# A change to a kernel

A Trainium2 kernel in Tile for eight cores. Each change is traced through the code before it is run; then its result is given, and at the end why.

## The inputs

From the reference program:

~~~python
D_MODEL = 1024
BATCH = 1
SEQ = 512
DEPTH = 2
GRID_W = 64
CTX_LEN = 256
N_MIXERS = 3
EPS = 1e-6
POOL_WINDOWS = (2, 4, 8, 16)
POOL_GROUPS = 4
POOL_GW = D_MODEL // POOL_GROUPS
HEAD_DIM = 128
N_HEADS = D_MODEL // HEAD_DIM
N_KV_HEADS = N_HEADS // 2
QKV_WIDTH = (N_HEADS + 2 * N_KV_HEADS) * HEAD_DIM
ROPE_BASE = 10000.0
Q_BLOCK = 128
CHUNK = 128
GMLP_HALF = 2 * D_MODEL
GMLP_GROUPS = 8
GMLP_GW = GMLP_HALF // GMLP_GROUPS
D_FF = 4 * D_MODEL
kernel_name = "hybrid_pool_gqa_gmlp_dit_block"
_drawn_inputs = setup_float32
def setup_float32(seed: int = 0) -> dict:
    key = jax.random.key(0)
    ks = jax.random.split(key, 24)
    f32 = jnp.float32
    D = D_MODEL
    nP, nA, nG = n_layers_of(0), n_layers_of(1), n_layers_of(2)
    def nrm(k, shape, s):
        return jax.random.normal(k, shape, f32) * s
    return {
        "x": nrm(ks[0], (BATCH, SEQ, D), 1.0),
        "c": nrm(ks[1], (BATCH, D), 1.0),
        "ctx": nrm(ks[2], (BATCH, CTX_LEN, D), 1.0),
        "c_ctx": nrm(ks[3], (D,), 1.0),
        "ada_w": nrm(ks[4], (DEPTH, D, 6 * D), 0.5 * D ** -0.5),
        "ada_b": nrm(ks[5], (DEPTH, 6 * D), 0.02),
        "norm_g": 1.0 + nrm(ks[6], (DEPTH, 2, D), 0.02),
        "mlp_w1": nrm(ks[7], (DEPTH, D, D_FF), D ** -0.5),
        "mlp_w2": nrm(ks[8], (DEPTH, D_FF, D), D_FF ** -0.5),
        "pool_w": nrm(ks[9], (nP, POOL_GROUPS, POOL_GW, POOL_GW), POOL_GW ** -0.5),
        "pool_scale": 1.0 + nrm(ks[10], (nP, D), 0.02),
        "attn_w_qkv": nrm(ks[11], (nA, D, QKV_WIDTH), D ** -0.5),
        "attn_w_o": nrm(ks[12], (nA, N_HEADS * HEAD_DIM, D), (N_HEADS * HEAD_DIM) ** -0.5),
        "attn_q_g": 1.0 + nrm(ks[13], (nA, HEAD_DIM), 0.02),
        "attn_k_g": 1.0 + nrm(ks[14], (nA, HEAD_DIM), 0.02),
        "gm_w_in": nrm(ks[15], (nG, D, 2 * GMLP_HALF), D ** -0.5),
        "gm_ln_g": 1.0 + nrm(ks[16], (nG, GMLP_HALF), 0.02),
        "gm_ln_b": nrm(ks[17], (nG, GMLP_HALF), 0.02),
        "gm_ws": nrm(ks[18], (nG, GMLP_GROUPS, CHUNK, CHUNK), CHUNK ** -0.5),
        "gm_bs": nrm(ks[19], (nG, GMLP_GROUPS, CHUNK), 0.02),
        "gm_w_out": nrm(ks[20], (nG, GMLP_HALF, D), GMLP_HALF ** -0.5),
        "final_g": 1.0 + nrm(ks[21], (D,), 0.02),
    }
def setup_float32(seed=0):
    import zlib
    import numpy as np
    out = dict(_drawn_inputs(seed))
    spreads = {}
    factors = {'ctx': 5.938,
     'norm_g': 4.136,
     'pool_scale': 8.0,
     'attn_q_g': 26.809,
     'attn_k_g': 28.134,
     'final_g': 7.471}
    for name, (base, spread) in spreads.items():
        noise = np.random.default_rng([zlib.crc32(name.encode()), seed]).standard_normal(out[name].shape)
        drawn = base * np.exp(spread * noise) if base else spread * noise
        out[name] = __import__('jax').numpy.asarray(drawn.astype(out[name].dtype))
    for name, factor in factors.items():
        out[name] = (out[name] * factor).astype(out[name].dtype)
    return out
def setup_inputs():
    return {k: jnp.asarray(v).astype(jnp.bfloat16) for k, v in setup_float32(0).items()}
~~~

## The kernel

This version passes the check below. Parts that the changes do not touch are left out, as marked.

~~~python
import numpy as np
import concourse.bass as bass
from concourse import mybir
from concourse.expressions import smax, smin
from concourse.masks import make_identity
F32 = mybir.dt.float32
BF16 = mybir.dt.bfloat16
F16 = mybir.dt.float16
ALU = mybir.AluOpType
ACT = mybir.ActivationFunctionType
AX = mybir.AxisListType
EPS = 1e-6
SEMS = 27
WINDOWS = (2, 4, 8, 16)
def input_shard_spec():
    X = ("core_a", "core_b", "hbm")
    return {
        "ada_w": (None, None, X),
        "ada_b": (None, X),
        "mlp_w1": (None, None, X),
        "mlp_w2": (None, X, None),
        "attn_w_o": (None, X, None),
    }
# ... lines 24 to 36 left out
def rope_table():
    pos = np.arange(512).reshape(8, 2, 32).transpose(1, 0, 2).reshape(-1)
    inv = 10000.0 ** (-np.arange(0, 64, 2, dtype=np.float64) / 64)
    ang_r, ang_c = inv[:, None] * (pos // 64)[None], inv[:, None] * (pos % 64)[None]
    cos = np.concatenate([np.cos(ang_r)] * 2 + [np.cos(ang_c)] * 2)
    sin = np.concatenate([np.sin(ang_r)] * 2 + [np.sin(ang_c)] * 2)
    rot = np.zeros((128, 128))
    for base in (0, 64):
        for i in range(32):
            rot[base + 32 + i, base + i] = -1.0
            rot[base + i, base + 32 + i] = 1.0
    return np.concatenate([cos, sin, rot], 1).astype(np.float16)
def kernel(tc, ins, outs):
# ... lines 50 to 59 left out
    ):
        VAR = (0, 0, 1)
        def psum(name):
            return pp.tile([128, 512], F32, name=name, tag="one")
        def psum2(name):
            return pp2.tile([128, 2, 512], F32, name=name, tag="two")
        def kt(ps, n):
            return ps[:, 0 : 8 * n].rearrange("p (k t) -> p k t", k=8)
        def const(shape, dt, name, tag=None):
            return cp.tile(shape, dt, name=name, **({"tag": tag} if tag else {}))
# ... lines 70 to 72 left out
        a_all = [const([128, 8, 8, 32], F16, f"a_all{s}") for s in range(3)]
        rcv = [const([128, 8, 256], BF16, f"rcv{s}") for s in range(3)]
        rcvo = [const([128, 8, 128], BF16, f"rcvo{t}") for t in range(4)]
        rcv1 = [const([128, 8, 128], BF16, f"rcv1{t}") for t in range(4)]
        fin = const([112, 8, 1024], BF16, "fin")
        finv = [fin[32 * t : 32 * t + 16] for t in range(4)]
        shared = [t[:] for t in (*mods, *m_all, *m1_all, *a_all, *rcv, *rcvo, *rcv1)] + finv
        adaw = [const([128, 8, 768], BF16, f"adaw{l}") for l in range(2)]
        w1 = [const([128, 8, 512], BF16, "w1_0", "wa")]
        w2 = [const([128, 4, 1024], BF16, "w2_0", "wb")]
        wqkv = const([128, 8, 3, 128], BF16, "wqkv")
        wo = const([128, 1024], BF16, "wo")
        rtab = const([128, 1152], F16, "rtab")
        poolw = const([128, 4, 2, 256], BF16, "poolw")
        idb = const([128, 128], BF16, "idb")
        idh = const([128, 128], F16, "idh")
        ones = const([128, 128], BF16, "ones")
        ones_h = const([128, 128], BF16, "ones_h")
        epst = const([128, 1], F32, "epst")
        S1 = const([16, 128], BF16, "S1")
# ... lines 93 to 95 left out
        ptab = const([128, 5, 96], F16, "ptab")
        def rsqrt_eps(dst, src):
            nc.scalar.activation(dst, src, ACT.Ln, bias=epst[:])
            nc.scalar.activation(dst, dst, ACT.Exp, scale=-0.5)
# ... lines 100 to 102 left out
        ):
            sems = list(cc.sems)
            def bcast(dst, src, **kw):
                sem = sems.pop(0)
                inc = cc.remote_dma_broadcast_einops(dst, src, remote_sem=sem, **kw)
                return lambda full: cc.wait_inc(sem, inc, acquire=[full])
            def gather(dst, src):
                bcast(dst[:].rearrange("p r k t -> p r (k t)"), src[:].rearrange("p k t -> p (k t)"),
                      repeat="R p f -> S p R f")(dst[:])
            def scatter(dst, src):
                bcast(dst[:], src[:].rearrange("p s d t -> p s (d t)"), rearrange="R p S f -> S p R f")(dst[:])
            def gate(t):
                nc.gpsimd.memset(t, 0.0)
            vecsrc = lambda ap: ap.rearrange("(a b) -> a b", b=128)
            adasrc = [ins["ada_w"][l, :, :].rearrange("(k p) n -> p k n", p=128) for l in range(2)]
            nc.sync.dma_start(out=S1[0:8, :], in_=vecsrc(ins["c"][0, :]))
            nc.scalar.dma_start(out=S1[8:16, :], in_=vecsrc(ins["c_ctx"][:]))
            nc.scalar.preload_act_table_set("natural_log_exp_and_others")
            for kk in range(3):
                nc.sync.dma_start(out=adaw[0][:, 2 * kk : 2 * kk + 2, :], in_=adasrc[0][:, 2 * kk : 2 * kk + 2, :])
            nc.scalar.dma_start(out=S2[0:12, :], in_=ins["ada_b"][:, :].rearrange("l (a b) -> (l a) b", b=128))
            nc.vector.memset(epst[:], EPS)
            nc.vector.memset(ones[:], 1.0 / 1024)
            nc.vector.memset(ones_h[:], 1.0 / 128)
# ... lines 127 to 136 left out
            pc = pp.tile([128, 16], BF16, name="pc", tag="one")
# ... lines 138 to 140 left out
            ex = wp.tile([128, 16], F32, name="ex")
# ... lines 142 to 146 left out
            sil = wp.tile([128, 16], F32, name="sil")
# ... lines 148 to 152 left out
            def ada_mm(l, ps, pieces):
                for q in pieces:
                    for j in range(6):
                        for k in (2 * q, 2 * q + 1):
                            nc.tensor.matmul(
                                ps[:, 24 * q + 4 * j : 24 * q + 4 * j + 4],
                                adaw[l][:, k, 128 * j : 128 * j + 128], s4[:, k, :],
                                start=k == 2 * q, stop=k == 2 * q + 1,
                            )
            def ada_out(l, ps):
                tmp = wp.tile([128, 6, 2], F32, name=f"mt{l}")
# ... lines 164 to 176 left out
            scr = wp.tile([128, 1024], BF16, name="scr")
            ssx = wp.tile([128, 1], F32, name="ssx")
            nc.scalar.activation(scr[:], xt[:], ACT.Square, scale=1.0 / 32, accum_out=ssx[:])
            rx = wp.tile([128, 1], F32, name="rx")
# ... lines 181 to 193 left out
            xn = wp.tile([128, 1024], F16, name="xn")
# ... lines 195 to 199 left out
            pv = pp.tile([128, 52], BF16, name="pv", tag="one")
# ... lines 201 to 209 left out
            for k in range(8):
# ... lines 211 to 213 left out
                )
            def chunk(l, q):
                return mods[l][:, 8 * q : 8 * q + 8, :]
            def gscale(l, i, q, name):
                t = const([128, 8, 2], F32, name)
                nc.vector.scalar_tensor_tensor(
                    t[:], chunk(l, q), 1.0, normg(l, i).unsqueeze(2).broadcast_to((128, 8, 2)), ALU.add, ALU.mult
                )
                return t
            def ch(sc, var, n):
                return sc[:, :, var : var + 1].broadcast_to((128, 8, n))
            def vmul(dst, a, b):
                nc.vector.tensor_tensor(dst, a, b, ALU.mult)
            def vadd(dst, a, b):
                nc.vector.tensor_tensor(dst, a, b, ALU.add)
            class Chain:
                def __init__(self, n, var, name, G, h_prev, A, B, dst):
                    self.n, self.var, self.name, self.G, self.h_prev = n, var, name, G, h_prev
                    self.A, self.B, self.dst = A, B, dst
                    self.h = const([128, 8, n], F32, f"h{name}")
                def residual(self, ps):
                    n = self.n
                    vmul(self.h[:], kt(ps, n), ch(self.G, self.var, n))
                    vadd(self.h[:], self.h[:], self.h_prev)
                    self.sq = rp.tile([128, 8, n], BF16, name="sq", tag=f"sq{n}")
                    nc.scalar.activation(self.sq[:], self.h[:], ACT.Square)
                    self.u = rp.tile([128, 8, n], F32, name="u", tag=f"u{n}")
                    vmul(self.u[:], self.h[:], ch(self.A, self.var, n))
                def stat(self):
                    n = self.n
                    ps = psum(f"ss{self.name}")
                    for k in range(8):
                        nc.tensor.matmul(ps[:, 0:n], ones[:], self.sq[:, k, :], start=k == 0, stop=k == 7)
                    self.rs = rp.tile([128, n], F32, name="rs", tag=f"rs{n}")
                    rsqrt_eps(self.rs[:], ps[:, 0:n])
                def finish(self):
                    n = self.n
                    m = rp.tile([128, 8, n], F16, name="m", tag=f"m{n}")
                    vmul(self.u[:], self.u[:], self.rs[:].unsqueeze(1).broadcast_to((128, 8, n)))
                    vadd(m[:], self.u[:], ch(self.B, self.var, n))
                    gather(self.dst, m)
            def reduce_pe(buf, name, n):
                ps = psum(f"red{name}")
                for r in range(8):
                    nc.tensor.matmul(ps[:, 0 : 8 * n], idb[:], buf[:, r, :], start=r == 0, stop=r == 7)
                return ps
# ... lines 260 to 264 left out
            def pool_scale(s):
                pT[s] = wp.tile([128, 8, 32], F16, name=f"pT{s}")
                vmul(
                    pT[s][:].rearrange("p (a b) t -> p a b t", a=2), ppv[:, :, :, 32 * s : 32 * s + 32],
                    A0[:, :, VAR[s] : VAR[s] + 1].rearrange("p (a b) t -> p a b t", a=2).broadcast_to((128, 2, 4, 32)),
                )
            def pool_mm(s):
                py[s] = psum(f"py{s}")
                for dt in range(8):
                    for k in range(2):
                        nc.tensor.matmul(
                            py[s][:, 32 * dt : 32 * dt + 32],
                            poolw[:, dt // 2, k, 128 * (dt % 2) : 128 * (dt % 2) + 128],
                            pT[s][:, 2 * (dt // 2) + k, :], start=k == 0, stop=k == 1,
                        )
            pool_scale(0)
            pool_mm(0)
            pool_scale(1)
            pool_mm(1)
            vmul(Gp[:], chunk(0, 2), psc.unsqueeze(2).broadcast_to((128, 8, 2)))
            A1 = gscale(0, 1, 4, "A1")
            c0 = [
                Chain(32, VAR[s], f"0{s}", Gp, xT[:, :, 32 * s : 32 * s + 32], A1, chunk(0, 3), m_all[s])
                for s in range(3)
            ]
            c0[0].residual(py[0])
            c0[0].stat()
            pool_scale(2)
            pool_mm(2)
            c0[1].residual(py[1])
            c0[0].finish()
            gate(w2[0][0:1, 0, 0:1])
            gate(adaw[1][0:1, 4, 0:1])
            nc.sync.dma_start(out=w2[0][:], in_=ins["mlp_w2"][0, :, :].rearrange("(k p) n -> p k n", p=128))
            nc.sync.dma_start(out=adaw[1][:, 4:8, :], in_=adasrc[1][:, 4:8, :])
            c0[1].stat()
            c0[2].residual(py[2])
            c0[1].finish()
            c0[2].stat()
            c0[2].finish()
            kv = pid // 2
            wsrc = ins["attn_w_qkv"][0, :, :].rearrange("(k p) n -> p k n", p=128)
            nc.gpsimd.dma_start(out=wqkv[:, :, 0, :], in_=wsrc[:, :, bass.ds(pid * 128, 128)])
            nc.gpsimd.dma_start(out=wqkv[:, :, 1, :], in_=wsrc[:, :, bass.ds(kv * 128 + 1024, 128)])
            nc.gpsimd.dma_start(out=wqkv[:, :, 2, :], in_=wsrc[:, :, bass.ds(kv * 128 + 1536, 128)])
            gate(rtab[0:1, 0:1])
            nc.sync.dma_start(out=rtab[:], in_=rtab_d[:, :])
            nc.sync.dma_start(out=S3[0:1, :], in_=ins["attn_q_g"][:, :])
            nc.sync.dma_start(out=S3[1:2, :], in_=ins["attn_k_g"][:, :])
            nc.sync.dma_start(out=S3[2:10, :], in_=vecsrc(ins["final_g"][:]))
            def mlp0(s, hooks):
                z = rp.tile([128, 4, 256], BF16, name="z", tag="z")
                for f in range(4):
                    ps = psum("pz")
                    pvw = ps[:, 0:256].rearrange("p (r t) -> p r t", r=8)
                    for k in range(8):
                        nc.tensor.matmul(
                            pvw, w1[0][:, k, 128 * f : 128 * f + 128], m_all[s][:, :, k, :],
                            start=k == 0, stop=k == 7,
                        )
                    r = rp.tile([128, 256], F32, name="relu", tag="t2")
                    nc.scalar.activation(r[:], ps[:, 0:256], ACT.Relu)
                    vmul(z[:, f], r[:], r[:])
                    hooks.get(("f", f), lambda: None)()
                part = rp.tile([128, 8, 8, 32], BF16, name="part", tag="part")
                for dt in range(8):
                    ps = psum("po")
                    for f in range(4):
                        nc.tensor.matmul(
                            ps[:, 0:256], w2[0][:, f, 128 * dt : 128 * dt + 128], z[:, f],
                            start=f == 0, stop=f == 3,
                        )
                    copy_to(part[:, :, dt, :], ps, dt)
                    hooks.get(("d", dt), lambda: None)()
                scatter(rcv[s], part)
            def copy_to(dst, ps, i):
                src = ps[:, 0:256].rearrange("p (r t) -> p r t", r=8)
                if i % 2:
                    nc.vector.tensor_copy(dst, src)
                else:
                    nc.scalar.activation(dst, src, ACT.Copy)
# ... lines 346 to 349 left out
            AB = {}
            def ada1_tail():
                ada_mm(1, pa1v, (2, 3))
                ada_out(1, pa1v)
            def ada1_scales():
                AB[2] = gscale(1, 0, 1, "A2")
                AB[3] = gscale(1, 1, 4, "A3")
                for s in range(3):
                    c1[s] = Chain(32, VAR[s], f"1{s}", chunk(0, 5), c0[s].h[:], AB[2], chunk(1, 0), a_all[s])
            rotm, cosm = [], []
            fdiag = const([128, 8, 128], BF16, "fdiag")
            def rope_consts():
                pg = pp.tile([128, 10], BF16, name="pg", tag="one")
                nc.tensor.transpose(pg[:], S3[:], idb[0:10, 0:10])
                nc.vector.tensor_copy(vec3[:], pg[:])
                for k in range(8):
                    nc.vector.tensor_scalar(fdiag[:, k, :], idb[:], fg[:, k : k + 1], None, ALU.mult)
                for i, g in enumerate((qg, kg)):
                    gs = const([128, 1], F32, f"gs{i}")
                    nc.vector.tensor_scalar(gs[:], g, 128.0 ** -0.5 if i == 0 else 1.0, None, ALU.mult)
                    rm = const([128, 128], F16, f"rm{i}")
                    nc.vector.tensor_scalar(rm[:], rtab[:, 1024:1152], gs[:], None, ALU.mult)
                    cm = const([128, 512], F16, f"cm{i}")
                    nc.vector.tensor_scalar(cm[:], rtab[:, 0:512], gs[:], None, ALU.mult)
                    rotm.append(rm)
                    cosm.append(cm)
            def load1():
                gate(wo[0:1, 0:1])
                nc.sync.dma_start(out=wo[:], in_=ins["attn_w_o"][0, :, :])
            mlp0(0, {("f", 3): ada1_tail})
            mlp0(1, {
                ("f", 0): ada1_scales,
                ("f", 3): lambda: c1[0].residual(reduce_pe(rcv[0], "00", 32)),
                ("d", 1): lambda: c1[0].stat(),
                ("d", 3): lambda: c1[0].finish(),
            })
            load1()
            mlp0(2, {
                ("f", 2): rope_consts,
                ("f", 3): lambda: c1[1].residual(reduce_pe(rcv[1], "01", 32)),
                ("d", 1): lambda: c1[1].stat(),
                ("d", 3): lambda: c1[1].finish(),
            })
            w1.append(const([128, 8, 512], BF16, "w1_1", "wa"))
# ... lines 394 to 398 left out
            V = const([128, 6, 128], BF16, "V")
            def project(ps, s, c):
                for k in range(8):
                    nc.tensor.matmul(
                        ps[:, 0:256].rearrange("p (r t) -> p r t", r=8), wqkv[:, k, c, :], a_all[s][:, :, k, :],
                        start=k == 0, stop=k == 7,
                    )
            def square(ps):
                sq = rp.tile([128, 256], BF16, name="hsq", tag="hsq")
                nc.scalar.activation(sq[:], ps[:, 0:256], ACT.Square)
                return sq
            def head_stat(sq):
                ss = psum("hs")
                nc.tensor.matmul(ss[:, 0:256], ones_h[:], sq[:], start=True, stop=True)
                rs = rp.tile([128, 256], F32, name="hrs", tag="hrs")
                rsqrt_eps(rs[:], ss[:, 0:256])
                return rs
            def normed(ps, rs):
                xh = rp.tile([128, 256], F16, name="xh", tag="xh")
                vmul(xh[:], ps[:, 0:256], rs[:])
                return xh
            def rope(i, s, xh, dst):
                pr = psum("pr")
                nc.tensor.matmul(pr[:, 0:256], rotm[i][:], xh[:], start=True, stop=True)
                t1 = rp.tile([128, 256], F32, name="t1", tag="t1")
                vmul(t1[:], xh[:], cosm[i][:, 256 * s : 256 * s + 256])
                t2 = rp.tile([128, 256], F32, name="t2", tag="t2")
                vmul(t2[:], pr[:, 0:256], rtab[:, 512 + 256 * s : 768 + 256 * s])
                three = lambda t: t.rearrange("p (r u t) -> p r u t", r=8, u=2)
                if i:
                    vadd(dst, t1[:], t2[:])
                else:
                    vadd(dst.rearrange("p (u r t) -> p r u t", r=8, u=2), three(t1[:]), three(t2[:]))
            def v_copy(ps):
                vT = rp.tile([128, 256], BF16, name="vT", tag="vT")
                nc.scalar.activation(vT[:], ps[:, 0:256], ACT.Copy)
                return vT
            def v_trans(s, vT):
                pt = pp.tile([128, 2, 128], BF16, name="ptv", tag="one")
                for i in range(2):
                    nc.tensor.transpose(pt[:, i, :], vT[:, 128 * i : 128 * i + 128], idb[:])
                nc.vector.tensor_copy(V[:, 2 * s : 2 * s + 2, :], pt[:])
            pj = [psum2(f"pj{s}") for s in range(2)]
            pk = [pj[s][:, 0, :] for s in range(2)]
            pq = [pj[s][:, 1, :] for s in range(2)]
            pvs = [None] * 3
            def project_v(s):
                pvs[s] = psum(f"pvs{s}")
                project(pvs[s], s, 2)
                return v_copy(pvs[s])
            kd = lambda s: kT[:, 256 * s : 256 * s + 256]
            project(pk[0], 0, 1)
            sqk = square(pk[0])
            project(pq[0], 0, 0)
            sqq = square(pq[0])
            rk = head_stat(sqk)
            vT0 = project_v(0)
            xk = normed(pk[0], rk)
            rq = head_stat(sqq)
            project(pk[1], 1, 1)
            sqk = square(pk[1])
            rope(1, 0, xk, kd(0))
            xq = normed(pq[0], rq)
            c1[2].residual(reduce_pe(rcv[2], "02", 32))
            project(pq[1], 1, 0)
            sqq = square(pq[1])
            rk = head_stat(sqk)
            rope(0, 0, xq, qT[0][:])
            c1[2].stat()
            c1[2].finish()
            vT1 = project_v(1)
            xk = normed(pk[1], rk)
            rq = head_stat(sqq)
            v_trans(0, vT0)
            rope(1, 1, xk, kd(1))
            xq = normed(pq[1], rq)
            v_trans(1, vT1)
            rope(0, 1, xq, qT[1][:])
            pkc = psum("pkc")
            project(pkc, 2, 1)
            sqk = square(pkc)
            vT2 = project_v(2)
            rk = head_stat(sqk)
            kn = normed(pkc, rk)
            nc.vector.tensor_scalar(kd(2), kn[:], kg, None, ALU.mult)
            v_trans(2, vT2)
            def scores(t):
                sc = psum2("sc")
                for i in range(2):
                    nc.tensor.matmul(
                        sc[:, i, 0:384], qT[t // 2][:, 128 * (t % 2) : 128 * (t % 2) + 128],
                        kT[:, 384 * i : 384 * i + 384], start=True, stop=True,
                    )
                return sc
            def softmax(sc):
                scv = sc[:, :, 0:384]
                nm = rp.tile([128, 1], F32, name="nm")
                nc.vector.tensor_reduce(nm[:], scv, AX.XY, ALU.max, negate=True)
                p = rp.tile([128, 768], F16, name="p")
                sm = rp.tile([128, 1], F32, name="sm")
                nc.scalar.activation(
                    p[:].rearrange("p (a b) -> p a b", a=2), scv, ACT.Exp, bias=nm[:], accum_out=sm[:]
                )
                return p, sm
            def diag(sm):
                rsm = rp.tile([128, 1], F32, name="rsm")
                nc.vector.reciprocal(rsm[:], sm[:])
                D = rp.tile([128, 128], F16, name="D")
                nc.vector.tensor_scalar(D[:], idh[:], rsm[:], None, ALU.mult)
                return D
            def trans(p, D):
                pTs = rp.tile([128, 6, 128], BF16, name="pTs")
                for half in range(2):
                    pt = psum("ptr")
                    for i in range(3):
                        kk = 3 * half + i
                        nc.tensor.matmul(
                            pt[:, 128 * i : 128 * i + 128], p[:, 128 * kk : 128 * kk + 128], D[:],
                            start=True, stop=True,
                        )
                    dst = pTs[:, 3 * half : 3 * half + 3].rearrange("p a b -> p (a b)")
                    if half:
                        nc.vector.tensor_copy(dst, pt[:, 0:384])
                    else:
                        nc.scalar.activation(dst, pt[:, 0:384], ACT.Copy)
                return pTs
            def attend(t, pTs):
                po = psum("poT")
                for kk in range(6):
                    nc.tensor.matmul(po[:, 0:128], V[:, kk], pTs[:, kk], start=kk == 0, stop=kk == 5)
                oT = rp.tile([128, 128], BF16, name="oT", tag="oT")
                nc.scalar.activation(oT[:], po[:, 0:128], ACT.Copy)
                return oT
            def copy_half(part, ps, half):
                src = ps[:].rearrange("p (d r t) -> p r d t", d=4, r=8)
                dst = part[:, :, 4 * half : 4 * half + 4, :]
                if half:
                    nc.vector.tensor_copy(dst, src)
                else:
                    nc.scalar.activation(dst, src, ACT.Copy)
            def out_proj(t, oT):
                part = rp.tile([128, 8, 8, 16], BF16, name="parto", tag="parto")
                for half in range(2):
                    ps = psum("pw")
                    for i in range(4):
                        dt = 4 * half + i
                        nc.tensor.matmul(
                            ps[:, 128 * i : 128 * i + 128], wo[:, 128 * dt : 128 * dt + 128], oT[:],
                            start=True, stop=True,
                        )
                    copy_half(part, ps, half)
                scatter(rcvo[t], part)
            def mlp1(t, hooks):
                hook = lambda *key: [fn() for fn in hooks.get(key, ())]
                z = rp.tile([128, 4, 128], BF16, name="z1", tag="z1")
                for g in range(2):
                    ps = psum("pz1")
                    for i in range(2):
                        f = 2 * g + i
                        pvw = ps[:, 128 * i : 128 * i + 128].rearrange("p (r t) -> p r t", r=8)
                        for k in range(8):
                            nc.tensor.matmul(
                                pvw, w1[1][:, k, 128 * f : 128 * f + 128], m1_all[t][:, :, k, :],
                                start=k == 0, stop=k == 7,
                            )
                    r = rp.tile([128, 256], F32, name="relu", tag="t2")
                    nc.scalar.activation(r[:], ps[:, 0:256], ACT.Relu)
                    vmul(z[:, 2 * g : 2 * g + 2].rearrange("p a b -> p (a b)"), r[:], r[:])
                    hook("f", g)
                part = rp.tile([128, 8, 8, 16], BF16, name="parto", tag="parto")
                for half in range(2):
                    ps = psum("po1")
                    for i in range(4):
                        dt = 4 * half + i
                        for f in range(4):
                            nc.tensor.matmul(
                                ps[:, 128 * i : 128 * i + 128], w2[1][:, f, 128 * dt : 128 * dt + 128], z[:, f],
                                start=f == 0, stop=f == 3,
                            )
                    copy_half(part, ps, half)
                    hook("d", half)
                scatter(rcv1[t], part)
            class Last:
                def __init__(self, t):
                    self.t = t
                def residual(self):
                    ps = reduce_pe(rcv1[self.t], f"1{self.t}", 16)
                    hf = rp.tile([128, 8, 16], F32, name="h4", tag="h4")
                    vmul(hf[:], kt(ps, 16), ch(chunk(1, 5), 0, 16))
                    self.h = rp.tile([128, 8, 16], BF16, name="h4b", tag="h4b")
                    vadd(self.h[:], hf[:], c2[self.t].h[:])
                    self.sq = rp.tile([128, 8, 16], BF16, name="sq", tag="sq16")
                    nc.scalar.activation(self.sq[:], self.h[:], ACT.Square)
                def stat(self):
                    pot = psum2("pot")
                    for k in range(8):
                        nc.tensor.matmul(
                            pot[0:16, k // 4, 128 * (k % 4) : 128 * (k % 4) + 128],
                            self.h[:, k, :], fdiag[:, k, :], start=True, stop=True,
                        )
                    ps = psum("ssf")
                    for k in range(8):
                        nc.tensor.matmul(ps[0:16, 0:1], self.sq[:, k, :], ones[:, 0:1], start=k == 0, stop=k == 7)
                    rs = rp.tile([16, 1], F32, name="rsf", tag="rsf")
                    nc.scalar.activation(rs[:], ps[0:16, 0:1], ACT.Ln, bias=epst[0:16])
                    nc.scalar.activation(rs[:], rs[:], ACT.Exp, scale=-0.5)
                    self.pot, self.rs = pot, rs
                def store(self):
                    t = self.t
                    ot = ots[32 * t : 32 * t + 16]
                    nc.vector.tensor_scalar(ot[:, 0:512], self.pot[0:16, 0, :], self.rs[:], None, ALU.mult)
                    nc.scalar.activation(ot[:, 512:1024], self.pot[0:16, 1, :], ACT.Copy, scale=self.rs[:])
                    bcast(finv[t], ot, repeat="R p f -> S p R f")(finv[t])
                    nc.sync.dma_start(
                        out=out[0, :, :].rearrange("(r s p) f -> s p r f", s=4, p=16)[t], in_=finv[t]
                    )
# ... lines 615 to 621 left out
            ]
            last = [Last(t) for t in range(4)]
            red = lambda t: c2[t].residual(reduce_pe(rcvo[t], f"o{t}", 16))
            sc0, sc1 = scores(0), scores(1)
            p0 = softmax(sc0)
            p1 = softmax(sc1)
            D0 = diag(p0[1])
            t0 = trans(p0[0], D0)
            sc2 = scores(2)
            p2 = softmax(sc2)
            D1 = diag(p1[1])
            o0 = attend(0, t0)
            t1 = trans(p1[0], D1)
            out_proj(0, o0)
            sc3 = scores(3)
            p3 = softmax(sc3)
            D2 = diag(p2[1])
            o1 = attend(1, t1)
            t2 = trans(p2[0], D2)
            out_proj(1, o1)
            red(0)
            D3 = diag(p3[1])
            o2 = attend(2, t2)
            c2[0].stat()
            t3 = trans(p3[0], D3)
            out_proj(2, o2)
            c2[0].finish()
            red(1)
            o3 = attend(3, t3)
            c2[1].stat()
            out_proj(3, o3)
            c2[1].finish()
            red(2)
            c2[2].stat()
            c2[2].finish()
            mlp1(0, {("f", 0): [lambda: red(3)], ("f", 1): [c2[3].stat, c2[3].finish]})
            mlp1(1, {})
            mlp1(2, {("f", 0): [last[0].residual], ("f", 1): [last[0].stat], ("d", 0): [last[0].store]})
            mlp1(3, {("f", 0): [last[1].residual], ("f", 1): [last[1].stat], ("d", 0): [last[1].store, last[2].residual]})
            last[2].stat()
            last[2].store()
            last[3].residual()
            last[3].stat()
            last[3].store()
~~~

## The check

Each version is built for the chip and then run in the instruction-level simulator with its race detector on. The run must end, and the outputs must be finite and agree with the reference within bounds. A version can fail by a data race, a semaphore race, a deadlock, NaN or inf, wrong values, a read of memory that it has not written, or a refusal by the build. The simulator fills memory that was never written with NaN and refuses most reads of bytes that still belong to an earlier tile. Tile gives a tile its slot at its first write; tiles of one tag take their slots in the order in which the code first writes them, while other ready work may be reordered; a deadlock over slots is found when the kernel is built. The race detector takes semaphore waits and drains, with what follows from them, as order. Queue order serves between TensorE's matmuls and transposes, except in the row-tile case below; on another engine it does not order a compute instruction's write after an earlier compute instruction's read, whatever the distance. It also counts as data races, when nothing orders them, two engines on one PSUM bank and 32-partition quadrant, reads included; two matmuls from different row tiles of one tiling mode into one bank and quadrant; and two Pool instructions in which different Q7 cores both read or both write the same 16 partitions, the cores being counted from each operand's start partition. A wait on an engine's compute instruction covers its earlier compute instructions. Most reads of SBUF or PSUM bytes last written under another tensor's name are refused, padding included.

## Change 1, to the kernel above

~~~diff
--- before.py
+++ after.py
@@ -10,7 +10,7 @@
 ACT = mybir.ActivationFunctionType
 AX = mybir.AxisListType
 EPS = 1e-6
-SEMS = 27
+SEMS = 28
 WINDOWS = (2, 4, 8, 16)
 def input_shard_spec():
     X = ("core_a", "core_b", "hbm")
@@ -73,14 +73,14 @@
         a_all = [const([128, 8, 8, 32], F16, f"a_all{s}") for s in range(3)]
         rcv = [const([128, 8, 256], BF16, f"rcv{s}") for s in range(3)]
         rcvo = [const([128, 8, 128], BF16, f"rcvo{t}") for t in range(4)]
-        rcv1 = [const([128, 8, 128], BF16, f"rcv1{t}") for t in range(4)]
+        rcv1 = [const([128, 8, 128], BF16, f"rcv1{t}") for t in range(3)]
+        rcv1 += [const([128, 8, 64], BF16, f"rcv13{h}") for h in range(2)]
         fin = const([112, 8, 1024], BF16, "fin")
         finv = [fin[32 * t : 32 * t + 16] for t in range(4)]
         shared = [t[:] for t in (*mods, *m_all, *m1_all, *a_all, *rcv, *rcvo, *rcv1)] + finv
-        adaw = [const([128, 8, 768], BF16, f"adaw{l}") for l in range(2)]
+        adaw = [const([128, 8, 768], BF16, f"adaw{l}", f"aw{l}") for l in range(2)]
         w1 = [const([128, 8, 512], BF16, "w1_0", "wa")]
         w2 = [const([128, 4, 1024], BF16, "w2_0", "wb")]
-        wqkv = const([128, 8, 3, 128], BF16, "wqkv")
         wo = const([128, 1024], BF16, "wo")
         rtab = const([128, 1152], F16, "rtab")
         poolw = const([128, 4, 2, 256], BF16, "poolw")
@@ -115,7 +115,7 @@
                 nc.gpsimd.memset(t, 0.0)
             vecsrc = lambda ap: ap.rearrange("(a b) -> a b", b=128)
             adasrc = [ins["ada_w"][l, :, :].rearrange("(k p) n -> p k n", p=128) for l in range(2)]
-            nc.sync.dma_start(out=S1[0:8, :], in_=vecsrc(ins["c"][0, :]))
+            nc.scalar.dma_start(out=S1[0:8, :], in_=vecsrc(ins["c"][0, :]))
             nc.scalar.dma_start(out=S1[8:16, :], in_=vecsrc(ins["c_ctx"][:]))
             nc.scalar.preload_act_table_set("natural_log_exp_and_others")
             for kk in range(3):
@@ -277,6 +277,10 @@
                             poolw[:, dt // 2, k, 128 * (dt % 2) : 128 * (dt % 2) + 128],
                             pT[s][:, 2 * (dt // 2) + k, :], start=k == 0, stop=k == 1,
                         )
+            def warm(n):
+                ps = psum("warm")
+                for _ in range(n):
+                    nc.tensor.matmul(ps[:], idb[:], xn[:, 0:512], start=True, stop=True)
             pool_scale(0)
             pool_mm(0)
             pool_scale(1)
@@ -289,10 +293,11 @@
             ]
             c0[0].residual(py[0])
             c0[0].stat()
+            warm(8)
             pool_scale(2)
+            c0[0].finish()
             pool_mm(2)
             c0[1].residual(py[1])
-            c0[0].finish()
             gate(w2[0][0:1, 0, 0:1])
             gate(adaw[1][0:1, 4, 0:1])
             nc.sync.dma_start(out=w2[0][:], in_=ins["mlp_w2"][0, :, :].rearrange("(k p) n -> p k n", p=128))
@@ -303,6 +308,7 @@
             c0[2].stat()
             c0[2].finish()
             kv = pid // 2
+            wqkv = const([128, 8, 3, 128], BF16, "wqkv", "aw0")
             wsrc = ins["attn_w_qkv"][0, :, :].rearrange("(k p) n -> p k n", p=128)
             nc.gpsimd.dma_start(out=wqkv[:, :, 0, :], in_=wsrc[:, :, bass.ds(pid * 128, 128)])
             nc.gpsimd.dma_start(out=wqkv[:, :, 1, :], in_=wsrc[:, :, bass.ds(kv * 128 + 1024, 128)])
@@ -363,14 +369,14 @@
                 nc.tensor.transpose(pg[:], S3[:], idb[0:10, 0:10])
                 nc.vector.tensor_copy(vec3[:], pg[:])
                 for k in range(8):
-                    nc.vector.tensor_scalar(fdiag[:, k, :], idb[:], fg[:, k : k + 1], None, ALU.mult)
+                    nc.gpsimd.tensor_scalar(fdiag[:, k, :], idb[:], fg[:, k : k + 1], None, ALU.mult)
                 for i, g in enumerate((qg, kg)):
                     gs = const([128, 1], F32, f"gs{i}")
-                    nc.vector.tensor_scalar(gs[:], g, 128.0 ** -0.5 if i == 0 else 1.0, None, ALU.mult)
+                    nc.gpsimd.tensor_scalar(gs[:], g, 128.0 ** -0.5 if i == 0 else 1.0, None, ALU.mult)
                     rm = const([128, 128], F16, f"rm{i}")
-                    nc.vector.tensor_scalar(rm[:], rtab[:, 1024:1152], gs[:], None, ALU.mult)
+                    nc.gpsimd.tensor_scalar(rm[:], rtab[:, 1024:1152], gs[:], None, ALU.mult)
                     cm = const([128, 512], F16, f"cm{i}")
-                    nc.vector.tensor_scalar(cm[:], rtab[:, 0:512], gs[:], None, ALU.mult)
+                    nc.gpsimd.tensor_scalar(cm[:], rtab[:, 0:512], gs[:], None, ALU.mult)
                     rotm.append(rm)
                     cosm.append(cm)
             def load1():
@@ -382,10 +388,10 @@
                 ("f", 3): lambda: c1[0].residual(reduce_pe(rcv[0], "00", 32)),
                 ("d", 1): lambda: c1[0].stat(),
                 ("d", 3): lambda: c1[0].finish(),
+                ("d", 5): rope_consts,
             })
             load1()
             mlp0(2, {
-                ("f", 2): rope_consts,
                 ("f", 3): lambda: c1[1].residual(reduce_pe(rcv[1], "01", 32)),
                 ("d", 1): lambda: c1[1].stat(),
                 ("d", 3): lambda: c1[1].finish(),
@@ -421,7 +427,7 @@
                 pr = psum("pr")
                 nc.tensor.matmul(pr[:, 0:256], rotm[i][:], xh[:], start=True, stop=True)
                 t1 = rp.tile([128, 256], F32, name="t1", tag="t1")
-                vmul(t1[:], xh[:], cosm[i][:, 256 * s : 256 * s + 256])
+                nc.gpsimd.tensor_mul(t1[:], xh[:], cosm[i][:, 256 * s : 256 * s + 256])
                 t2 = rp.tile([128, 256], F32, name="t2", tag="t2")
                 vmul(t2[:], pr[:, 0:256], rtab[:, 512 + 256 * s : 768 + 256 * s])
                 three = lambda t: t.rearrange("p (r u t) -> p r u t", r=8, u=2)
@@ -437,7 +443,7 @@
                 pt = pp.tile([128, 2, 128], BF16, name="ptv", tag="one")
                 for i in range(2):
                     nc.tensor.transpose(pt[:, i, :], vT[:, 128 * i : 128 * i + 128], idb[:])
-                nc.vector.tensor_copy(V[:, 2 * s : 2 * s + 2, :], pt[:])
+                nc.scalar.activation(V[:, 2 * s : 2 * s + 2, :], pt[:], ACT.Copy)
             pj = [psum2(f"pj{s}") for s in range(2)]
             pk = [pj[s][:, 0, :] for s in range(2)]
             pq = [pj[s][:, 1, :] for s in range(2)]
@@ -452,53 +458,56 @@
             project(pq[0], 0, 0)
             sqq = square(pq[0])
             rk = head_stat(sqk)
+            xk = normed(pk[0], rk)
             vT0 = project_v(0)
-            xk = normed(pk[0], rk)
+            redc = reduce_pe(rcv[2], "02", 32)
             rq = head_stat(sqq)
+            c1[2].residual(redc)
             project(pk[1], 1, 1)
             sqk = square(pk[1])
             rope(1, 0, xk, kd(0))
+            v_trans(0, vT0)
+            c1[2].stat()
             xq = normed(pq[0], rq)
-            c1[2].residual(reduce_pe(rcv[2], "02", 32))
             project(pq[1], 1, 0)
             sqq = square(pq[1])
+            c1[2].finish()
             rk = head_stat(sqk)
+            xk = normed(pk[1], rk)
             rope(0, 0, xq, qT[0][:])
-            c1[2].stat()
-            c1[2].finish()
             vT1 = project_v(1)
-            xk = normed(pk[1], rk)
+            rope(1, 1, xk, kd(1))
             rq = head_stat(sqq)
-            v_trans(0, vT0)
-            rope(1, 1, xk, kd(1))
             xq = normed(pq[1], rq)
             v_trans(1, vT1)
-            rope(0, 1, xq, qT[1][:])
+            def scores(t, sc, parts):
+                for lo, hi in parts:
+                    nc.tensor.matmul(
+                        sc[:, lo:hi], qT[t // 2][:, 128 * (t % 2) : 128 * (t % 2) + 128], kT[:, lo:hi],
+                        start=True, stop=True,
+                    )
+            def sctile():
+                return psum2("sc")[:].rearrange("p a b -> p (a b)")
+            def rowmax(dst, src):
+                nc.vector.tensor_reduce(dst, src, AX.X, ALU.max, negate=True)
+            sc = [None] * 4
+            nms = [None] * 4
+            for t in range(2):
+                sc[t] = sctile()
+                scores(t, sc[t], ((0, 512),))
+                nms[t] = rp.tile([128, 2], F32, name="nms", tag="nms")
+                rowmax(nms[t][:, 0:1], sc[t][:, 0:512])
             pkc = psum("pkc")
             project(pkc, 2, 1)
             sqk = square(pkc)
             vT2 = project_v(2)
             rk = head_stat(sqk)
-            kn = normed(pkc, rk)
-            nc.vector.tensor_scalar(kd(2), kn[:], kg, None, ALU.mult)
+            nc.vector.scalar_tensor_tensor(kd(2), pkc[:, 0:256], kg, rk[:], ALU.mult, ALU.mult)
             v_trans(2, vT2)
-            def scores(t):
-                sc = psum2("sc")
-                for i in range(2):
-                    nc.tensor.matmul(
-                        sc[:, i, 0:384], qT[t // 2][:, 128 * (t % 2) : 128 * (t % 2) + 128],
-                        kT[:, 384 * i : 384 * i + 384], start=True, stop=True,
-                    )
-                return sc
-            def softmax(sc):
-                scv = sc[:, :, 0:384]
-                nm = rp.tile([128, 1], F32, name="nm")
-                nc.vector.tensor_reduce(nm[:], scv, AX.XY, ALU.max, negate=True)
+            def exps(t, nm):
                 p = rp.tile([128, 768], F16, name="p")
                 sm = rp.tile([128, 1], F32, name="sm")
-                nc.scalar.activation(
-                    p[:].rearrange("p (a b) -> p a b", a=2), scv, ACT.Exp, bias=nm[:], accum_out=sm[:]
-                )
+                nc.scalar.activation(p[:], sc[t][:, 0:768], ACT.Exp, bias=nm, accum_out=sm[:])
                 return p, sm
             def diag(sm):
                 rsm = rp.tile([128, 1], F32, name="rsm")
@@ -529,10 +538,10 @@
                 oT = rp.tile([128, 128], BF16, name="oT", tag="oT")
                 nc.scalar.activation(oT[:], po[:, 0:128], ACT.Copy)
                 return oT
-            def copy_half(part, ps, half):
-                src = ps[:].rearrange("p (d r t) -> p r d t", d=4, r=8)
-                dst = part[:, :, 4 * half : 4 * half + 4, :]
-                if half:
+            def copy_half(dst, ps, eng):
+                n = dst.shape[2]
+                src = ps.rearrange("p (d r t) -> p r d t", d=n, r=8)
+                if eng:
                     nc.vector.tensor_copy(dst, src)
                 else:
                     nc.scalar.activation(dst, src, ACT.Copy)
@@ -546,10 +555,9 @@
                             ps[:, 128 * i : 128 * i + 128], wo[:, 128 * dt : 128 * dt + 128], oT[:],
                             start=True, stop=True,
                         )
-                    copy_half(part, ps, half)
+                    copy_half(part[:, :, 4 * half : 4 * half + 4, :], ps[:], half)
                 scatter(rcvo[t], part)
-            def mlp1(t, hooks):
-                hook = lambda *key: [fn() for fn in hooks.get(key, ())]
+            def phase1(t, hooks):
                 z = rp.tile([128, 4, 128], BF16, name="z1", tag="z1")
                 for g in range(2):
                     ps = psum("pz1")
@@ -564,8 +572,12 @@
                     r = rp.tile([128, 256], F32, name="relu", tag="t2")
                     nc.scalar.activation(r[:], ps[:, 0:256], ACT.Relu)
                     vmul(z[:, 2 * g : 2 * g + 2].rearrange("p a b -> p (a b)"), r[:], r[:])
-                    hook("f", g)
-                part = rp.tile([128, 8, 8, 16], BF16, name="parto", tag="parto")
+                    for fn in hooks[g]:
+                        fn()
+                return z
+            def phase2(t, z, hooks=((), ())):
+                if t < 3:
+                    part = rp.tile([128, 8, 8, 16], BF16, name="parto", tag="parto")
                 for half in range(2):
                     ps = psum("po1")
                     for i in range(4):
@@ -575,39 +587,61 @@
                                 ps[:, 128 * i : 128 * i + 128], w2[1][:, f, 128 * dt : 128 * dt + 128], z[:, f],
                                 start=f == 0, stop=f == 3,
                             )
-                    copy_half(part, ps, half)
-                    hook("d", half)
-                scatter(rcv1[t], part)
+                    if t < 3:
+                        copy_half(part[:, :, 4 * half : 4 * half + 4, :], ps[:], half)
+                    else:
+                        ph = rp.tile([128, 8, 4, 16], BF16, name="parth", tag="parth")
+                        copy_half(ph[:, :, 0:2, :], ps[:, 0:256], 0)
+                        copy_half(ph[:, :, 2:4, :], ps[:, 256:512], 1)
+                        scatter(rcv1[3 + half], ph)
+                    for fn in hooks[half]:
+                        fn()
+                if t < 3:
+                    scatter(rcv1[t], part)
             class Last:
                 def __init__(self, t):
                     self.t = t
+                def reduce(self):
+                    if self.t < 3:
+                        self.red = reduce_pe(rcv1[self.t], f"1{self.t}", 16)
+                    else:
+                        self.red = psum("red13")
+                        self.reduce_half(0)
+                def reduce_half(self, h):
+                    for r in range(8):
+                        nc.tensor.matmul(
+                            self.red[:, 64 * h : 64 * h + 64], idb[:], rcv1[3 + h][:, r, :],
+                            start=r == 0, stop=r == 7,
+                        )
                 def residual(self):
-                    ps = reduce_pe(rcv1[self.t], f"1{self.t}", 16)
                     hf = rp.tile([128, 8, 16], F32, name="h4", tag="h4")
-                    vmul(hf[:], kt(ps, 16), ch(chunk(1, 5), 0, 16))
+                    vmul(hf[:], kt(self.red, 16), ch(chunk(1, 5), 0, 16))
                     self.h = rp.tile([128, 8, 16], BF16, name="h4b", tag="h4b")
                     vadd(self.h[:], hf[:], c2[self.t].h[:])
                     self.sq = rp.tile([128, 8, 16], BF16, name="sq", tag="sq16")
                     nc.scalar.activation(self.sq[:], self.h[:], ACT.Square)
                 def stat(self):
-                    pot = psum2("pot")
+                    pot = [psum(f"pot{i}") for i in range(2)]
+                    ps = psum2("ssf")[0:16, 0, :]
+                    def turn(lo, hi):
+                        for k in range(lo, hi):
+                            nc.tensor.matmul(
+                                pot[k // 4][0:16, 128 * (k % 4) : 128 * (k % 4) + 128],
+                                self.h[:, k, :], fdiag[:, k, :], start=True, stop=True,
+                            )
+                    turn(0, 4)
                     for k in range(8):
-                        nc.tensor.matmul(
-                            pot[0:16, k // 4, 128 * (k % 4) : 128 * (k % 4) + 128],
-                            self.h[:, k, :], fdiag[:, k, :], start=True, stop=True,
-                        )
-                    ps = psum("ssf")
-                    for k in range(8):
-                        nc.tensor.matmul(ps[0:16, 0:1], self.sq[:, k, :], ones[:, 0:1], start=k == 0, stop=k == 7)
+                        nc.tensor.matmul(ps[:, 0:1], self.sq[:, k, :], ones[:, 0:1], start=k == 0, stop=k == 7)
+                    turn(4, 8)
                     rs = rp.tile([16, 1], F32, name="rsf", tag="rsf")
-                    nc.scalar.activation(rs[:], ps[0:16, 0:1], ACT.Ln, bias=epst[0:16])
+                    nc.scalar.activation(rs[:], ps[:, 0:1], ACT.Ln, bias=epst[0:16])
                     nc.scalar.activation(rs[:], rs[:], ACT.Exp, scale=-0.5)
                     self.pot, self.rs = pot, rs
                 def store(self):
                     t = self.t
                     ot = ots[32 * t : 32 * t + 16]
-                    nc.vector.tensor_scalar(ot[:, 0:512], self.pot[0:16, 0, :], self.rs[:], None, ALU.mult)
-                    nc.scalar.activation(ot[:, 512:1024], self.pot[0:16, 1, :], ACT.Copy, scale=self.rs[:])
+                    nc.vector.tensor_scalar(ot[:, 0:512], self.pot[0][0:16, :], self.rs[:], None, ALU.mult)
+                    nc.scalar.activation(ot[:, 512:1024], self.pot[1][0:16, :], ACT.Copy, scale=self.rs[:])
                     bcast(finv[t], ot, repeat="R p f -> S p R f")(finv[t])
                     nc.sync.dma_start(
                         out=out[0, :, :].rearrange("(r s p) f -> s p r f", s=4, p=16)[t], in_=finv[t]
@@ -622,44 +656,58 @@
             ]
             last = [Last(t) for t in range(4)]
             red = lambda t: c2[t].residual(reduce_pe(rcvo[t], f"o{t}", 16))
-            sc0, sc1 = scores(0), scores(1)
-            p0 = softmax(sc0)
-            p1 = softmax(sc1)
-            D0 = diag(p0[1])
-            t0 = trans(p0[0], D0)
-            sc2 = scores(2)
-            p2 = softmax(sc2)
-            D1 = diag(p1[1])
-            o0 = attend(0, t0)
-            t1 = trans(p1[0], D1)
+            p = [None] * 4
+            D = [None] * 4
+            for t in range(2):
+                scores(t, sc[t], ((512, 768),))
+                rowmax(nms[t][:, 1:2], sc[t][:, 512:768])
+                nm = rp.tile([128, 1], F32, name="nm", tag="nm")
+                nc.vector.tensor_tensor(nm[:], nms[t][:, 0:1], nms[t][:, 1:2], ALU.min)
+                p[t] = exps(t, nm[:])
+            D[0] = diag(p[0][1])
+            pt0 = trans(p[0][0], D[0])
+            D[1] = diag(p[1][1])
+            rope(0, 1, xq, qT[1][:])
+            o0 = attend(0, pt0)
+            pt1 = trans(p[1][0], D[1])
             out_proj(0, o0)
-            sc3 = scores(3)
-            p3 = softmax(sc3)
-            D2 = diag(p2[1])
-            o1 = attend(1, t1)
-            t2 = trans(p2[0], D2)
+            def late_scores(t):
+                sc[t] = sctile()
+                scores(t, sc[t], ((0, 512), (512, 768)))
+                nm = rp.tile([128, 1], F32, name="nm", tag="nm")
+                rowmax(nm[:], sc[t][:, 0:768])
+                return nm
+            nm2 = late_scores(2)
+            o1 = attend(1, pt1)
             out_proj(1, o1)
+            p[2] = exps(2, nm2[:])
+            nm3 = late_scores(3)
             red(0)
-            D3 = diag(p3[1])
-            o2 = attend(2, t2)
             c2[0].stat()
-            t3 = trans(p3[0], D3)
+            D[2] = diag(p[2][1])
+            pt2 = trans(p[2][0], D[2])
+            c2[0].finish()
+            p[3] = exps(3, nm3[:])
+            o2 = attend(2, pt2)
+            red(1)
+            D[3] = diag(p[3][1])
+            pt3 = trans(p[3][0], D[3])
             out_proj(2, o2)
-            c2[0].finish()
-            red(1)
-            o3 = attend(3, t3)
             c2[1].stat()
+            o3 = attend(3, pt3)
+            c2[1].finish()
             out_proj(3, o3)
-            c2[1].finish()
-            red(2)
-            c2[2].stat()
-            c2[2].finish()
-            mlp1(0, {("f", 0): [lambda: red(3)], ("f", 1): [c2[3].stat, c2[3].finish]})
-            mlp1(1, {})
-            mlp1(2, {("f", 0): [last[0].residual], ("f", 1): [last[0].stat], ("d", 0): [last[0].store]})
-            mlp1(3, {("f", 0): [last[1].residual], ("f", 1): [last[1].stat], ("d", 0): [last[1].store, last[2].residual]})
-            last[2].stat()
+            z0 = phase1(0, ([lambda: red(2)], [c2[2].stat, c2[2].finish]))
+            z1 = phase1(1, ([lambda: red(3)], [c2[3].stat, c2[3].finish]))
+            phase2(0, z0)
+            z2 = phase1(2, ([], [last[0].reduce, last[0].residual]))
+            phase2(1, z1, ([last[0].stat, last[0].store], []))
+            z3 = phase1(3, ([], [last[1].reduce, last[1].residual]))
+            phase2(2, z2, ([last[1].stat, last[1].store], []))
+            phase2(3, z3, ([last[2].reduce, last[2].residual], [last[2].stat]))
+            last[3].reduce()
             last[2].store()
+            last[3].reduce_half(1)
             last[3].residual()
             last[3].stat()
             last[3].store()
~~~

### Trace

1. The diff in order:
   - `SEMS` goes from 27 to 28.
   - `rcv1` becomes three [128,8,128] tiles plus two [128,8,64] tiles.
   - `adaw` gets tags `aw0`/`aw1`, and `wqkv` is created later under `aw0`.
   - The `S1[0:8]` load moves to the scalar queue.
   - `warm(8)` is new, with one PSUM tile of tag `one`. `c0[0].finish` moves ahead of `pool_mm(2)`.
   - In `rope_consts`, `fdiag`, `gs`, `rm` and `cm` go to gpsimd, and the call moves to hook `("d", 5)` of `mlp0(1)`. The `t1` product of `rope` goes to gpsimd, and the V copy goes to scalar.
   - The projection stretch is reordered, and scores are split at column 512 with partial maxima in `nms`. `kd(2)` is one fused instruction.
   - `copy_half` takes views, `mlp1` splits into `phase1`/`phase2`, and tile 3 is scattered in two halves (`parth`).
   - `pot` becomes two `one` tiles and `ssf` a `two` tile.
   - The tail is reordered.

2. Semaphores. Each `bcast` pops one. From the printed buffers: mods 2 (one per layer, sent in the partly omitted part), m_all 3, m1_all 4, a_all 3, rcv 3, rcvo 4, rcv1 4, finv 4, which makes 27. Now rcv1 is 5, so 28, equal to the new constant. Every core runs the same Python order, so the nth pop names the same transfer everywhere.

3. Does `wqkv` in slot `aw0` overwrite weights still in use? `adaw[0]` holds 8·768·2 = 12288 bytes; `wqkv` holds 6144. The printed later use is `ada_mm(1, pa1v, (2, 3))`, which reads `adaw[1]`. Tile makes the first `wqkv` DMA wait for the release of `adaw[0]`. The three DMAs fill columns 0, 1 and 2 of axis 2 for all 8 k, so all of `wqkv` is written under its own name. `project` is its only printed reader and comes later. The omitted layer-0 calls precede `chunk(0, 2)`, which needs their result.

4. `warm`: `nc.tensor.matmul(ps[:], idb[:], xn[:, 0:512], ...)`. Stationary bf16 with moving f16 is the mix already in `wqkv` × `a_all`. The output is 512 fp32, one bank. Is `xn` written on all rows? Its writer is not printed. `xt[:]`, from which the statistic is taken, spans 128 rows, and `xn` has the same 1024 columns. Nothing reads the warm bank. First writes of tag `one` run py0, py1, ss00, warm, py2, ss01. Py0 is released by `c0[0].residual`, ss00 by its Ln, warm by its last matmul. None of these releases needs a later tile of the tag, so no slot cycle forms.

5. Pool work. `fdiag`, `gs`, `rm`, `cm` and `t1` have all operands in SBUF: `idb`, `rtab`, `vec3` columns, `xh`, `cosm`. PSUM `pg` is still copied to `vec3` by vector, and `pr` is still read by vector. All operands start at partition 0 with 128 rows, so each Q7 core keeps to its own 16 partitions. `gs` is written then read on Pool with matching cores, and Tile tracks that dependency. S3 and `rtab` are requested before `mlp0`; `pg` needs the S3 DMAs, `rm` and `cm` need the `rtab` DMA, and Tile adds the waits.

6. Could a Pool operation stand behind a remote wait that needs it? `c1[2].finish` precedes the `t1` of `rope(0, 0)`. The wait needs all cores' sends of that gather, and each send depends on `c1[2].residual` and `stat`, which use `rcv[2]` and no later rope. By induction over the common order this closes.

7. Projection tags. `xh`: xk0 is consumed by `rope(1,0)`, then xq0, then xk1 before `rope(0,0)` reads xq0. Two are live. Would one slot hang? The rope operations on xq0 do not need xk1, so they are ready and can go first. xq1 is held until the late `rope(0, 1, xq, qT[1][:])`. The old `kn` used this tag after it and is gone, and the name `xq` is not rebound. `hrs` runs rk0, rq0, rk1, rq1, rk2, each read before the next but one is written.

8. Tag `two`: pj0, pj1, sc0, sc1, sc2, sc3, then `ssf`. Pj0's last reader is `normed(pq[0], rq)`, pj1's is `normed(pq[1], rq)`; both precede `sctile()`. With two slots sc0 and sc1 fill them and remain through `exps(0)` and `exps(1)`. Between lie only `one` tiles (pkc, pvs2, hs, ptv). Sc2 follows `exps(0)`, sc3 follows `exps(1)`.

9. Score values. First part: kT columns 0:512 = kd(0), kd(1), written by `rope(1,0)` and `rope(1,1)`. Second: 512:768 = kd(2), written by the fused instruction. Each matmul stays inside one bank (512, then 256 columns). `negate=True` gives −max; the minimum of two is minus the overall maximum, right for the Exp bias. `p` now takes 768 contiguous scores; block kk=4 is 512:640, matching V[:,4] from `v_trans(2)`. Tiles 0 and 1 use `qT[0]`; 2 and 3 use `qT[1]`, written before `late_scores(2)`.

10. `scalar_tensor_tensor(kd(2), pkc[:, 0:256], kg, rk[:], ...)` computes (pkc·kg)·rk: only pkc is in PSUM, within the Trainium skill's limit of one PSUM tensor input for VectorE. The result drops one f16 rounding.

11. `copy_half` on `ph`: `n = dst.shape[2]` = 2, source 256 columns = 2·8·16. Columns 0:256 go by scalar, 256:512 by vector, both in the same `po1` bank. Is that a bank conflict? Both belong to one PSUM tensor, and Tile serializes two engines on one bank of a tensor. Half 1 covers dt 4..7 and goes to `rcv1[4]`. Every byte of ph, 8·4·16, is written before its scatter; f = 64 matches the destination.

12. `red13`: half 0 sums into 0:64, half 1 into 64:128 of one bank. Half 1's first start clears bits of the bank, but group 0 has already issued stop at r=7, and the Trainium skill's PSUM page says only bits are cleared, not data. `kt(self.red, 16)` then reads k = 0..7 as 0:128. Its first read follows `reduce_half(1)`.

13. `Last.stat`: pot[0], pot[1] and ssf lie in separate banks, so the statistic chain between the `turn` calls is undisturbed. `store` reads pot[0] with vector and pot[1] with scalar. At the end, pots of tile 2, red13, and pots of tile 3 are first written in that order; `last[2].store` frees the first pair without needing red13.

14. Phases. z0 and z1 are live together; z2 follows `phase2(0)`, z3 follows `phase2(1)`. `m1_all[2]` is sent in hook 1 of `phase1(0)`, `m1_all[3]` in hook 1 of `phase1(1)`, both before their readers. `last[0].reduce` follows `scatter(rcv1[0])`; `last[2].reduce` follows `phase2(2)`. Space: `wqkv`'s 6144 bytes leave; `parth` adds 1024 per slot, so growth is not a concern.

15. Nothing found fails. The riskiest new access is `wqkv` over `adaw[0]`, closed by its release dependency and the three full DMAs. Next is `red13`, closed by `stop=r == 7` before half 1 starts. Residual doubt lies in the omitted writer of `xn`. The forecast is a pass.

Verdict before the run: it passes the check (chance of passing: 83 in 100).

### Result

The version passed the check.

## Why change 1 passed

A near version deadlocked:

~~~text
concourse.bass_interp.DeadlockException: Deadlock detected!
Tile sc_1057 (needed by I-1058, InstMatmult from kernel.py::484) is waiting for a slot of tag 'two' of pool 'ps2' (bufs=2); all of that tag's slots are held by pj1_903, sc_1053.
If the tiles on a line above must be live at the same time, raise bufs= for their tag or give some of them another tag.
Core 0, ins I-1060, InstTensorReduce from kernel.py::491 deadlocked waiting for instruction I-1058, InstMatmult from kernel.py::484 to complete in instruction I-1060
Core 0, ins I-1062, InstMatmult from kernel.py::408 deadlocked waiting for instruction I-1058, InstMatmult from kernel.py::484 to start in instruction I-1062
[cut]
~~~

From that version to this one:

~~~diff
--- before.py
+++ after.py
@@ -479,4 +479,5 @@
             rope(1, 1, xk, kd(1))
             rq = head_stat(sqq)
+            xq = normed(pq[1], rq)
             v_trans(1, vT1)
             def scores(t, sc, parts):
@@ -504,5 +505,4 @@
             nc.vector.scalar_tensor_tensor(kd(2), pkc[:, 0:256], kg, rk[:], ALU.mult, ALU.mult)
             v_trans(2, vT2)
-            xq = normed(pq[1], rq)
             def exps(t, nm):
                 p = rp.tile([128, 768], F16, name="p")
~~~

The tightest place is tag `two`. The message gives it `bufs=2`, and `pj0` and `pj1` fill both slots until `normed(pq[0], rq)` and `normed(pq[1], rq)`, their last readers. The loop over `sctile()` needs both slots back: `sc[0]` and `sc[1]` stay live until `exps`. The line that keeps it right is `xq = normed(pq[1], rq)`, printed before `v_trans(1, vT1)` and so before the first `sctile()`. Its inputs come from `project(pq[1], 1, 0)` and `head_stat(sqq)`, neither of which needs a score tile.

The near version has that line only after `v_trans(2, vT2)`. There `sc_1053` took one slot, `pj1_903` still held the other, and `sc_1057` waited. `I-1060`, the `InstTensorReduce` of `rowmax`, waited for matmul `I-1058`. `I-1062`, likely a matmul of `project(pkc, 2, 1)`, waited for `I-1058` to start. The missing reader of `pj1` likely stood behind `I-1060` on VectorE; the cut message does not print it.

The deciding rule, from the code and the message: the last read of a tile that holds a slot must not be queued behind work that waits for that slot. Tile found the cycle while building, so nothing reached a chip.

The trace in hindsight. The forecast was right. Step 8 decided it: it names `normed(pq[1], rq)` as the last reader of pj1 and places it before `sctile()`. Step 15 ranks `wqkv` over `adaw[0]` as the riskiest and leaves this place out.

No conclusion here is false, but step 6 guards against something that cannot arise: the declared wait executes nothing and holds no engine, so the Pool `t1` cannot stand behind it; later accesses of `a_all[2]` wait for the count. The recounts hold: 28 semaphores, 12288 and 6144 bytes, 256 columns per copy.

Step 2's two mods transfers, step 3's layer-0 calls and step 4's `xn` writer rest on left-out lines. Step 8's two slots were a guess that the message confirms. Step 7's one-slot reordering argument stays a guess. The pass settles, for the simulator, the doubt over `xn` and the slot counts.

To carry over. When a reordering places new tiles of a full PSUM tag between an older tile's writes and its last read, find that last read and check that it is issued before the first write that needs the slot, and before work on the same engine that waits for that write.
